# A change to a kernel

A Trainium2 kernel in raw Bass. Each change is traced through the code before it is run; then its result is given, and at the end why.

## The inputs

From the reference program:

~~~python
D_MODEL = 1024
BATCH = 1
SEQ = 512
DEPTH = 2
N_MIXERS = 2
N_A_LAYERS = (DEPTH + 1) // 2
N_B_LAYERS = DEPTH // 2
HG_EXPAND = 128
HG_HEADS = D_MODEL // HG_EXPAND
HG_KDIM = HG_EXPAND
HG_VDIM = D_MODEL // HG_HEADS
HG_CHUNK = 32
ATT_HEAD_DIM = 128
ATT_HEADS = D_MODEL // ATT_HEAD_DIM
DILATED_GROUPS = ((128, 1), (512, 4), (2048, 16))
N_GROUPS = len(DILATED_GROUPS)
ATT_QKV_COLS = N_GROUPS * 3 * ATT_HEADS * ATT_HEAD_DIM
ROPE_THETA = 500000.0
ROPE_DIM = ATT_HEAD_DIM // 4
D_FF = -(-(8 * D_MODEL) // (3 * 256)) * 256
NORM_EPS = 1e-6
ATT_HEADS_2 = 8
ATT_KV_HEADS = 2
ATT_HEAD_DIM_2 = 64
ATT_GROUP = ATT_HEADS_2 // ATT_KV_HEADS
WINDOW = 128
ATT_BLOCK = 128
ROPE_DIM_2 = ATT_HEAD_DIM_2 // 4
M_HEADS = 4
M_QK_DIM = 64
M_V_DIM = 128
M_CHUNK = 64
D_FF_2 = 4 * D_MODEL
EPS = 1e-6
ATT_Q_W = ATT_HEADS_2 * ATT_HEAD_DIM_2
ATT_KV_W = ATT_KV_HEADS * ATT_HEAD_DIM_2
M_QK_W = M_HEADS * M_QK_DIM
M_V_W = M_HEADS * M_V_DIM
D_IN = sum(IN_WIDTHS)
def setup_inputs(seed=0):
    out = dict(first_inputs(seed))
    for name, value in second_inputs(seed + 1).items():
        if name != "x":
            out[name + "_2"] = value
    return out
def setup_inputs(seed=0):
    import zlib
    import numpy as np
    out = dict(_drawn_inputs(seed))
    spreads = {}
    factors = {'norm_mix_2': 6.487,
     'att_q_norm_2': 8.0,
     'att_k_norm_2': 8.0,
     'att_sinks_2': 34.363,
     'm_head_norm_2': 8.0,
     'norm_ffn_2': 3.713}
    for name, (base, spread) in spreads.items():
        noise = np.random.default_rng([zlib.crc32(name.encode()), seed]).standard_normal(out[name].shape)
        drawn = base * np.exp(spread * noise) if base else spread * noise
        out[name] = jnp.asarray(drawn.astype(out[name].dtype))
    for name, factor in factors.items():
        out[name] = (out[name] * factor).astype(out[name].dtype)
    return out
~~~

## The kernel

This version passes the check below. Parts that the changes do not touch are left out, as marked.

~~~python
import concourse.bass as bass
import numpy as np
from concourse import mybir
from contextlib import ExitStack
F32 = mybir.dt.float32
F32R = mybir.dt.float32r
BF16 = mybir.dt.bfloat16
U16 = mybir.dt.uint16
I32 = mybir.dt.int32
ACT = mybir.ActivationFunctionType
ALU = mybir.AluOpType
AX = mybir.AxisListType.X
P = 128
S = 512
D = 1024
KT = D // P
TB = S // P
# ... lines 18 to 20 left out
ATT_HEADS, GROUPS = 8, 3
# ... lines 22 to 25 left out
SW_HEADS, SW_DIM = 8, 64
M_HEADS, M_CHUNK, M_DK = 4, 64, 64
FF2 = 4096
Z = {"q_a": 0, "k_a": 512, "v_a": 640, "q_m": 768, "k_m": 1024, "v_m": 1280, "o_m": 1792, "if": 2304, "gate": 2312}
ADA_BLOCKS = 12
ADA_FIRST = 4
SLOTS = 3
def constants():
# ... lines 34 to 50 left out
    first = {k: np.asarray(v, np.float32) for k, v in f.items()}
# ... lines 52 to 63 left out
    sel4 = np.zeros((P, M_HEADS, P))
    for h in range(M_HEADS):
# ... lines 66 to 89 left out
    return first, second, masks
def pack(parts):
    at, where = 0, {}
    for k, v in parts.items():
        where[k] = (at, at + v.shape[1])
        at += v.shape[1]
    return np.ascontiguousarray(np.concatenate(list(parts.values()), 1)), where
# ... lines 97 to 113 left out
def gemm_plan():
    plan, order = {}, []
    def add(name, blocks, ktiles, evictor):
        chunks = -(-ktiles // 4)
        order.append(name)
        plan[name] = dict(blocks=blocks, chunks=chunks, ktiles=ktiles, evictor=evictor)
    def ffn1(l):
        for half, n in enumerate(FF1_TILES):
            add(f"ffn_in{l}{half}", n // 2, KT, "dve")
# ... lines 123 to 127 left out
    for p in range(4):
        add(f"at_qk{p}", 3, KT, "act")
# ... lines 130 to 149 left out
def build(nc, a, out, where1, where2, where3, stop=None):
    plan, order, n_chunks = gemm_plan()
# ... lines 152 to 157 left out
    def sem(name):
        return ctx.enter_context(nc.semaphore(name))
    with ctx:
# ... lines 161 to 165 left out
        w_hi = [sb(f"w_hi{i}", [P, 4, 512], F32R) for i in range(SLOTS)]
        with ExitStack() as room:
            raw = [sb(f"raw{i}", [P, 4, 512], F32, room) for i in range(SLOTS)]
        w_lo = [sb(f"w_lo{i}", [P, 4, 512], F32R) for i in range(SLOTS)]
# ... lines 170 to 175 left out
        rstd, gbias = last_columns[:, 0:3 * TB].rearrange("p (a j) -> p a j", a=3), last_columns[0:M_HEADS, 12:16]
# ... lines 177 to 191 left out
        with ExitStack() as room:
            at_v = sb("at_v", [P, TB, GROUPS * D], F32, room)
            at_qk = sb("at_qk", [P, 2, 2 * GROUPS, S], F32, room)
        with ExitStack() as room:
            gate = sb("gate", [P, 16, S], F32, room)
            with ExitStack() as sub:
                z_km, z_vm = sb("z_km", [P, TB, 256], F32, sub), sb("z_vm", [P, TB, M_HEADS, P + 1], F32, sub)
                z_om, z_if = sb("z_om", [P, 4, S], F32, sub), sb("z_if", [M_HEADS, 2, S], F32, sub)
                srow = sb("srow", [M_HEADS, 8, 8], F32, sub)
                with ExitStack() as sub2:
                    z_q = sb("z_q", [P, 4, S], F32, sub2)
                    z_v = sb("z_v", [P, TB, P], F32, sub2)
                    sel_r, max_hi, max_lo = (sb(n, [M_HEADS, 512], F32R, sub2) for n in ("sel_r", "max_row_hi", "max_row_lo"))
                with ExitStack() as sub2:
                    m_state = sb("m_state", [P, 7, P + 1], F32, sub2)
                    sb("up_to_64_bytes", [M_HEADS, 8], F32, sub2)
                    decay_hi, decay_lo = (sb(n, [M_HEADS, 512], F32R, sub2) for n in ("decay_row_hi", "decay_row_lo"))
# ... lines 209 to 219 left out
        row = [cosT[0:M_HEADS, :], masks[0:M_HEADS, 2 * S:4 * S].bitcast(F32), sinT[0:M_HEADS, :],
               masks[0:M_HEADS, 0:2 * S].bitcast(F32)]
        mcol, sinks_neg = mod[:, 0:80], mod[:, 80:96]
        z_qm = yT[:, 6:8, :]
        G = ctx.enter_context(nc.psum_tensor("G", [P, 4, 512], F32))
        X = ctx.enter_context(nc.psum_tensor("X", [P, 4, 512], F32))
        s_raw = [sem(f"raw_landed{i}") for i in range(SLOTS)]
# ... lines 227 to 231 left out
        s_ada_first = [[sem(f"first_ada_landed{p}_{i}") for i in range(2)] for p in range(ADA_FIRST)]
# ... lines 233 to 250 left out
        ms = {k: sem("mlstm_" + k) for k in ("softplus", "rows", "rows_exp", "rows_upper", "rows_split", "columns", "columns_copied", "k_transposed", "k_copied", "exponents", "weights_exp",
# ... lines 252 to 263 left out
        rhs_a, rows_b = tmp[:, 0, 0:P], tmp[:, 0, P:2 * P]
        flat = lambda t: t.rearrange("p a s -> p (a s)")
        x_view = flat(yT[:, :, :]).rearrange("p (b n) -> p b n", b=TB)
        Xf = flat(X[:, :, :])
        u_full = flat(n_tokens[:, :, :]).rearrange("p (k s) -> p k s", k=KT)
        out_view = X[:, 2:4, :].rearrange("p b (i c) -> p (b i) c", c=256)
        banks, banksf = (X, G), (Xf, flat(G[:, :, :]))
        LBC, HNG, MHN = 104, 112, 120
        NMIX, NFFN, QN, KN = 64, 80, 96, 98
# ... lines 273 to 278 stand in the diff
        def att_mask(i):
            lo = sum(sum(att_width(j)) + 32 * (j + 1) for j in range(i))
            return lo, lo + att_width(i)[0] + 64 * (i + 1)
        def att_start(t):
            return 18 + 12 * (t // TB) + 3 * (t % TB)
        def att_at(T, after):
            return [t for t in range(ATT_TILES) if att_start(t) + after == T]
        att_last = att_start(ATT_TILES - 1) + 8
        def att_place(b, m):
# ... lines 288 to 309 left out
        def heads_at(T, after):
            return [h for h in range(M_HEADS) if head_start(h) + after == T]
# ... lines 312 to 320 left out
        ON_PE = {1: 2, 2: 2}
        first_raw = [t.rearrange("p (s k n) -> p s k n", s=2, k=4) for t in (flat(hg_q[:, :, :]), flat(hg_f[:, :, :]), flat(hg_v[:, :, :]), flat(hg_g[:, :, :]))]
# ... lines 323 to 335 left out
        def ada_index(name, b):
            first = {"ffn_in00": ADA_FIRST + 7, "ffn_out00": ADA_FIRST + 13, "ffn_in01": ADA_FIRST + 15}
            return first[name] + b if name in first and (name, b) != ("ffn_in00", 0) else None
        TAILS = {"hg_out": "ffn_in00", "ffn_out01": "at_v", "at_out": "ffn_in10", "ffn_out11": "z0",
                 "mo0": "ff_in00", "ff_out01": "z1", "mo1": "ff_in10"}
        HEADS = set(TAILS.values())
        half = [slice(0, 256), slice(256, 512)]
        def half_tile(hf, m):
            return G[:, 2 * hf + m // 2, (m % 2) * 256:(m % 2) * 256 + 256]
        def half_pair(hf, i):
            return G[:, 2 * hf + i, :].rearrange("p (m c) -> p m c", m=2)
        def fold(t):
            return t.rearrange("p (h c) -> p h c", h=2)
        def summed_tile(name, b, m):
            if name in HEADS and b == 0 and name != "at_v":
                return G[:, m // 2::2, (m % 2) * 256:(m % 2) * 256 + 256]
            return fold(G[:, m, :])
# ... lines 353 to 357 left out
                return mix[:, col + k:col + k + 1], mod[:, m + k:m + k + 1]
            c0 = {"ffn_out11": NMIX, "mo0": NFFN, "ff_out01": NMIX + 8, "mo1": NFFN + 8}[name]
            return cols_b[:, c0 + k:c0 + k + 1], None
        def blocks(name):
            return range(plan[name]["blocks"])
        def slot_of(name, b, s):
            g = plan[name]
            return (g["c0"] + b * g["chunks"] + s) % SLOTS
# ... lines 366 to 374 stand in the diff
            if s < g["chunks"] - 1:
                eng.wait_ge(s_inner, g["inner0"] + b * (g["chunks"] - 1) + s + 1)
            else:
                eng.wait_ge(s_tile, g["t0"] + 4 * b + 4)
        def source(name, s, b, k0, k1):
            rows = lambda w: w.rearrange("(t p) n -> p t n", p=P)[:, k0:k1, :]
            one = lambda w, n=512, off=0: [(0, rows(w)[:, :, bass.ds(b * 512 + off, n)])]
            if name == "hg":
                kind, hf = HG[b]
                return [(0, rows(a["hgrn_w_in"][0])[:, :, bass.ds(D * "qfvg".index(kind) + 512 * hf, 512)])]
            if name == "hg_out":
                return one(a["hgrn_w_out"][0])
            if name == "at_out":
                return one(a["attn_w_out"][0])
            if name == "at_v":
                return [(0, rows(a["attn_w_in"][0])[:, :, (b // 2) * 3 * D + 2 * D + (b % 2) * 512:][:, :, 0:512])]
            if name.startswith("at_qk"):
                w, p = rows(a["attn_w_in"][0]).rearrange("p t (g i h n) -> p t g i h n", g=GROUPS, i=3, h=ATT_HEADS), int(name[-1])
                return [(P * m, w[:, :, (4 * b + m) // 2 % 3, m % 2, 2 * p + (4 * b + m) // 6, :]) for m in range(4)]
            if name.startswith("ffn_in"):
                l, base = int(name[-2]), int(name[-1]) * FF1_TILES[0] * P
                w = rows(a["ffn_w_in"][l])
                return [(256 * i, w[:, :, bass.ds(b * 256 + (i * FF1 + base), 256)]) for i in range(2)]
            if name.startswith("ffn_out"):
                return one(a["ffn_w_out"][int(name[-2])])
# ... lines 400 to 406 stand in the diff
            if name.startswith("mo"):
                return one(a["w_out_2"][int(name[-1])])
            if name.startswith("ff_in"):
                return one(a["w_ff1_2"][int(name[-2])], off=int(name[-1]) * 2048)
            return one(a["w_ff2_2"][int(name[-2])])
        def first_row_tile(name):
            if name.startswith("ffn_out"):
                return int(name[-1]) * FF1_TILES[0]
            return int(name[-1]) * 16 if name.startswith("ff_out") else 0
        block = ctx.enter_context(nc.Block())
        @block.sync
        def _(sp):
            def chunk(name, s, b):
# ... lines 420 to 426 stand in the diff
                    for i in range(2):
                        (_, src), = source(name, s, b, k0 + i * nk // 2, k0 + (i + 1) * nk // 2)
                        sp.dma_start(raw[slot][:, i * nk // 2:(i + 1) * nk // 2, 0:src.shape[-1]],
                                     src).then_inc(s_raw[slot], 16)
            sp.dma_start(con1[:, :], a["con1"]).then_inc(s_con1, 16)
            sp.dma_start(x_view, a["x"][0].rearrange("(b p) n -> p b n", p=P)).then_inc(s_x, 16)
            w = a["ada_w"][0].rearrange("(s k p) n -> s p k n", p=P, k=4)
            for p, b in enumerate(FIRST_ADA):
                for i in range(2):
                    sp.dma_start(first_raw[p][:, i, :, :], w[i][:, :, 512 * b:512 * b + 512]).then_inc(s_ada_first[p][i], 16)
                if p == 1:
                    chunk(order[0], 0, 0)
            chunk(order[0], 1, 0)
            chunk(order[0], 0, 1)
            sp.dma_start(mask32[:, :], a["con2"][:, where2["mask32"][0]:where2["mask32"][1]]).then_inc(s_in, 16)
            sp.dma_start(sinks[:, :], a["att_sinks_2"].rearrange("l h -> (l h)").partition_broadcast(P)).then_inc(s_in, 16)
            with nc.allow_non_contiguous_dma(reason="sixteen gate biases"):
                for l in range(2):
                    for i in range(2):
                        sp.dma_start(gbias[:, 2 * l + i:2 * l + i + 1],
                                     a["m_gate_bias_2"][l:l + 1, 4 * i:4 * i + 4].rearrange("o h -> h o")).then_inc(s_in, 16)
            for name in order:
                g = plan[name]
                if name == "at_v":
# ... lines 451 to 453 left out
                    sp.dma_start(flat(selk[:, :, :]), a["con2"][:, where2["selk"][0]:where2["selk"][1]]).then_inc(s_con, 16)
                    sp.dma_start(sinT[:, :].bitcast(I32), a["positions"][0].partition_broadcast(P)).then_inc(s_con, 16)
                if name in ("z0", "z1"):
                    if name == "z0":
                        sp.wait_ge(s_rope1, 1)
                    else:
                        sp.wait_ge(ms["decay"], M_HEADS)
                    sp.dma_start(cosT[:, :], a["con2"][:, where2["cos2"][0]:where2["cos2"][1]]).then_inc(s_con2, 16)
                    sp.dma_start(sinT[:, :], a["con2"][:, where2["sin2"][0]:where2["sin2"][1]]).then_inc(s_con2, 16)
                for b in blocks(name):
                    for s in range(g["chunks"]):
                        c = g["c0"] + b * g["chunks"] + s
                        if c < SLOTS:
                            continue
                        wait_used(sp, c - SLOTS)
                        chunk(name, s, b)
# ... lines 470 to 475 left out
        def _(pool):
# ... lines 477 to 489 left out
        def _(act):
            n = Counts(act)
            sc = nc.scalar
            def split(name, b, s):
# ... lines 494 to 497 left out
                slot = c % SLOTS
                act.wait_ge(s_raw[slot], landed(c))
                nk, w = extent(c)
                sc.copy(w_hi[slot][:, 0:nk, 0:w], raw[slot][:, 0:nk, 0:w]).then_inc(s_hi, 1)
# ... lines 502 to 510 left out
            def evicted(g, b, m, *instructions):
                act.wait_ge(s_tile, b * 4 + (g["t0"] + m + 1))
                for f in instructions[:-1]:
                    f()
                instructions[-1]().then_inc(s_free["act"], 1)
            def nothing(g, b):
                pass
            def pair_summed(g, hf, i):
                if hf == 0:
                    act.wait_ge(s_part, parts[0] + 2 * i + 2)
                else:
                    act.wait_ge(s_tile, g["t0"] + 4 + 2 * i + 2)
            parts = [0]
            def norm_tail(name):
# ... lines 525 to 531 left out
                for m in range(4):
# ... lines 533 to 535 left out
                    else:
                        act.wait_ge(s_tile, g["t0"] + m + 1)
                        src = G[:, m, :]
# ... lines 539 to 543 left out
                def deviation(hf):
                    n.take(s_sqd)
                    j = slice(2 * hf, 2 * hf + 2)
                    n.give(sc.activation(rstd[:, 0, j], X[:, 0 if first_norm_of[0] else 2, j], ACT.Sqrt, bias=EPS, scale=1.0 / D), s_std)
# ... lines 548 to 558 left out
                def y_out(hf, ms):
                    for m in ms:
                        ins = sc.activation(yT[:, 4 + m, half[hf]], half_tile(hf, m), ACT.Identity, scale=mix[:, c0 + 12 + m:c0 + 13 + m])
# ... lines 562 to 565 left out
                def y_scale(k, cols):
                    n.give(sc.activation(yT[:, k, cols], yT[:, k, cols], ACT.Identity, scale=mix[:, c0 + 8 + k:c0 + 9 + k]), s_yout)
# ... lines 568 to 578 left out
                def u_hi_of(hf, k):
                    n.take(s_n)
                    shift = affine(name, k)[1]
                    if shift is None:
                        ins = sc.copy(u_hi[:, k, half[hf]], yT[:, k, half[hf]])
                    else:
                        ins = sc.activation(u_hi[:, k, half[hf]], yT[:, k, half[hf]], ACT.Identity, bias=shift)
# ... lines 586 to 664 left out
                parts[0] += 4
# ... lines 666 to 672 left out
            rows = [(rows_b[0:64, :], a["norm_g"].rearrange("l q (c p) -> (l q c) p", p=P)),
                    (rows_b[64:80, :], a["norm_mix_2"].rearrange("l (c p) -> (l c) p", p=P)),
                    (rows_b[80:96, :], a["norm_ffn_2"].rearrange("l (c p) -> (l c) p", p=P))]
            for r0, nm in ((QN, "att_q_norm_2"), (KN, "att_k_norm_2")):
                rows += [(rows_b[r0:r0 + 2, 64 * i:64 * i + 64], a[nm]) for i in range(2)]
            for dst, src in rows:
# ... lines 679 to 686 left out
            n.give(sc.activation(rstd[:, 0, :], stat[:, 0:TB], ACT.Sqrt, bias=EPS, scale=1.0 / D), st["std"])
            n.take(st["rstd"])
            for j in range(TB):
                n.give(sc.activation(n_tokens[:, j, :], x_view[:, j, :], ACT.Identity, scale=rstd[:, 1, j:j + 1]), st["x_normed"])
            def first_w(s):
                act.wait_ge(s_raw[s], 32)
                sc.copy(w_hi[s][:, :, :], raw[s][:, :, :]).then_inc(s_hi, 1)
            for k in (3, 2, 0, 1):
                n.take(st["normed_transposed"])
                n.give(sc.copy(tmp[:, k, :], X[:, k, :]), st["normed_copied"])
            first_w(0)
            for k in range(4, KT):
                n.take(st["normed_transposed"])
                sc.copy(tmp[:, k, :], G[:, k - 4, :]).then_inc(s_free["act"], 1)
            act.wait_ge(s_free["act"], 4)
            n.own(st["normed_copied"])
            for k in range(KT):
                if k % 4 == 0:
                    n.take(st["mix"])
                kw = dict(scale=mix[:, k:k + 1], bias=mod[:, k:k + 1])
                sc.activation(u_full[:, k, :], tmp[:, k, :], ACT.Identity, **kw)
                n.give(sc.activation(u_hi[:, k, :], tmp[:, k, :], ACT.Identity, **kw), s_uhi)
# ... lines 709 to 713 left out
            def hgrn(T):
                Dc, Di = (lambda h: hg_g[:, h % 4, :]), (lambda h: hg_g[:, 4 + h % 4, :])
                for hf in range(2):
# ... lines 717 to 724 left out
                    elif T == HG_LOGS[hf][1]:
# ... lines 726 to 728 left out
                        for h in range(4 * hf, 4 * hf + 4):
                            n.give(sc.activation(hg_f[:, h, :], hg_f[:, h, :], ACT.Ln, scale=lbc[:, 1, h:h + 1], bias=lbc[:, 0, h:h + 1]), hs["logs"])
# ... lines 731 to 734 left out
                for h in [h for h in range(HG_HEADS) if hg_back(h) == T]:
                    n.take(hs["transposed"])
                    n.give(sc.activation(hg_q[:, h, :], X[:, 1, :], ACT.Identity, scale=cols_a[:, HNG + h:HNG + h + 1]), hs["scaled"])
                for h in hg_at(T, 0):
                    n.take(hs["k_end_transposed"])
                    n.give(sc.copy(tmp[:, 1, :], X[:, 3, :]), hs["k_end_copied"])
                for h in hg_at(T, 3):
# ... lines 742 to 746 left out
                    n.give(sc.activation(rstd[:, 0, :], stat[:, 0:TB], ACT.Sqrt, bias=EPS, scale=1.0 / P), hs["std"])
            def hg_evict(b, m):
                kind, hf = HG[b]
                if kind == "q":
                    evicted(plan["hg"], b, m, lambda: sc.activation(hg_q[:, 4 * hf + m, :], G[:, m, :], ACT.Silu))
                elif kind == "f":
                    evicted(plan["hg"], b, m, lambda: sc.copy(hg_f[:, 4 * hf + m, :], G[:, m, :]))
                elif kind == "v":
                    evicted(plan["hg"], b, m, lambda: sc.copy(hg_v[:, m, 512 * hf:512 * hf + 512], G[:, m, :]))
                else:
                    if (hf, m) == (0, 0):
                        n.take(hs["ready"], 4)
                    evicted(plan["hg"], b, m, lambda: sc.activation(hg_g[:, 4 * hf + m, :], G[:, m, :], ACT.Silu))
# ... lines 760 to 771 left out
            def hg_upper(ks):
                for k in ks:
                    n.take(hs["done"])
                    n.give(sc.copy(u_hi[:, k, :], hg_g[:, k, :]), s_uhi)
            def attention(T):
                for t in att_at(T, 2):
# ... lines 778 to 780 left out
                    if i < TB - 1:
                        sc.copy(pt[:, 0:w0], X[:, 2, 0:w0])
                        ins = sc.copy(pt[0:32 * (i + 1), w0:w0 + 256], X[0:32 * (i + 1), 2, w0:w0 + 256])
                    else:
                        ins = sc.copy(pt, X[:, 2, :])
                    ins.then_inc(at["copied"], 1)
                for t in att_at(T, 1):
                    w = sum(att_width(t % TB)) + 32 * (t % TB + 1)
                    act.wait_ge(at["maximum"], t + 1)
                    c = 4 * (t % 2)
                    sc.activation(att_p[t % 2][:, 0:w], X[:, t % 2, 0:w], ACT.Exp, bias=stat[:, c + 1:c + 2], scale=ATT_SCALE,
                                  accum_out=stat[:, c + 2:c + 3]).then_inc(at["weights"], 1)
                for t in att_at(T, 7):
                    if t % TB == TB - 1:
                        h = t // TB
                        act.wait_ge(at["output_transposed"], h + 1)
                        sc.copy(yT[:, h, :].rearrange("p (i a r) -> p i a r", i=TB, r=4), X[:, 3, :].rearrange("p (i r a) -> p i a r", i=TB, r=4)).then_inc(at["done"], 1)
                        n.made(at["done"], 1)
            def attention_tick(T):
# ... lines 800 to 802 left out
                if 0 <= p < 4 and s == 1:
                    g = plan[f"at_qk{p}"]
# ... lines 805 to 807 left out
                    evicted(g, b, m, lambda: sc.copy(at_qk[:, par, place, :], G[:, m, :]))
                p, tau = divmod(T, ATT_TICKS)
                b, s, m = tau // 8, tau % 8 // 4, tau % 4
                if p < 4 and m == 2:
                    split(f"at_qk{p}", b, s)
# ... lines 813 to 817 left out
                for k in ks:
                    act.wait_ge(at["done"], k + 1)
                    n.own(at["done"])
                    n.give(sc.copy(u_hi[:, k, :], yT[:, k, :]), s_uhi)
            def window_keys(T, l):
# ... lines 823 to 825 left out
                elif T in (12, 13):
                    i = 2 * (T - 12)
                    n.take(ws["q_sums"])
                    n.give(sc.activation(tmp[:, i:i + 2, :], X[:, i:i + 2, :], ACT.Sqrt, bias=EPS, scale=1.0 / SW_DIM), ws["q_std"])
# ... lines 830 to 832 left out
                elif T == 16:
                    n.take(ws["k_sums"])
                    n.give(sc.activation(tmp[:, 4, :], X[:, 0, :], ACT.Sqrt, bias=EPS, scale=1.0 / SW_DIM), ws["k_std"])
                elif T == 24:
                    n.take(ws["k_spread"])
                    n.take(ws["q_scaled"])
                    n.give(sc.copy(tmp[:, 0:2, :], X[:, 0:2, :]), ws["k_ready"])
            def window(T, l):
                for u in win_at(T, 4):
                    n.take(ws["transposed"])
                    w = 2 * P * len(keys_of(u % 4))
                    n.give(sc.copy(win_pt[u % 2][:, 0:w], X[:, 2, 0:w]), ws["copied"])
                for u in win_at(T, 1):
                    c = 12 * (u % 2)
                    n.take(ws["maximum"])
                    for a_ in range(2):
                        sc.activation(win_p[u % 2][:, 256 * a_:256 * a_ + 256], X[:, a_, 0:256], ACT.Exp,
                                      bias=stat[:, c + 2 + a_:c + 3 + a_], scale=SW_DIM ** -0.5, accum_out=stat[:, c + 4 + a_:c + 5 + a_])
                    n.give(sc.activation(stat[:, c + 6:c + 8], stat[:, c + 6:c + 8], ACT.Exp), ws["weights"])
                for u in win_at(T, 6):
                    if u % 4 == 3:
                        n.take(ws["output"])
                        n.give(sc.copy(yT[:, u // 4, :], X[:, 3, :]), ws["done"])
            def m_gates(T):
                if T == 41:
                    act.wait_ge(s_free["act"], z_freed[0])
                    n.give(sc.activation(row[0], z_if[:, 1, :], ACT.Abs), s_act)
# ... lines 860 to 862 left out
                    n.give(sc.activation(row[0], row[0], ACT.Ln, bias=1.0), ms["softplus"])
                elif T == 51:
                    n.take(ms["rows"])
# ... lines 866 to 869 left out
                elif T == 53:
                    sc.copy(sel_r[:, :], sel4[0:M_HEADS, :])
                    n.give(sc.copy(max_hi[:, :], row[2]), ms["rows_upper"])
                elif T == 58:
                    n.own(ms["rows_exp"])
                    n.give(sc.copy(decay_hi[:, :], row[0]), ms["rows_upper"])
            z_freed = [0]
            def gate_sigmoids(T, l):
                if T == 64:
                    act.wait_ge(s_free["act"], plan[f"zg{l}"]["mine"] + 8)
                    n.give(sc.activation(z_om[:, :, :], z_om[:, :, :], ACT.Sigmoid), s_gate)
# ... lines 881 to 887 left out
            def mlstm(T):
                for pr in range(2):
                    if T == 61 + pr:
                        n.take(ms["k_transposed"])
                        n.give(sc.copy(tmp[:, (4, 6)[pr], :], X[:, 1 + pr, :]), ms["k_copied"])
                for h in heads_at(T, 1):
                    n.take(ms["exponents"])
                    for j in range(TB):
                        ins = sc.activation(tmp[:, (0, 5)[h % 2], blk(j)], X[:, 0, blk(j)], ACT.Exp, bias=mcol[:, 4 * j + h:4 * j + h + 1])
# ... lines 897 to 904 left out
            def z_ticks(l):
                z_freed[0] = plan[f"z{l}"]["mine"] + 20
                for T in range(8, Z_TICKS):
# ... lines 908 to 912 left out
                    if T == BR_TICK - 3:
                        act.wait_ge(s_inner, plan[f"zg{l}"]["inner0"] + plan[f"zg{l}"]["blocks"])
                        act.wait_ge(ws["done"], n.given[ws["done"]])
                        for k in range(4):
                            n.give(sc.copy(u_hi[:, k, :], yT[:, k, :]), s_uhi)
# ... lines 918 to 928 left out
            def m_split(T):
                for k in M_SPLIT.get(T, ()):
                    n.take(ms["done"])
                    n.give(sc.copy(u_hi[:, k, :], yT[:, k, :]), s_uhi)
            def z_evict(l, kind, b, m):
                g = plan[f"{kind}{l}"]
                if kind == "zg":
                    evicted(g, b, m, lambda: sc.copy(gate[:, b * 4 + m, :], G[:, m, :]))
# ... lines 937 to 957 stand in the diff
                    hg_ticks()
                elif name in TAILS:
                    norm_tail(name)
                elif name.startswith("ffn_in"):
                    def gates(g, b):
                        for m in range(2):
                            act.wait_ge(s_tile, b * 4 + (g["t0"] + m + 1))
                            act.wait_ge(s_free["dve"], b * 4 + (g["mine"] - 1 + m))
                            sc.activation(fold(silu_g[:, m, :]), summed_tile(name, b, m), ACT.Silu).then_inc(s_silu, 1)
                        for m in range(2):
                            act.wait_ge(s_free["dve"], b * 4 + (g["mine"] + 3 + m))
                            sc.copy(hid_hi[:, b * 2 + m, :], hid_f[:, m, :]).then_inc(s_fhi, 1)
# ... lines 970 to 972 left out
                elif name == "at_v":
                    linear(name, lambda g, b: [evicted(g, b, m, lambda: sc.copy(at_v[:, m, b * 512:b * 512 + 512], G[:, m, :])) for m in range(4)])
# ... lines 975 to 978 left out
                    n.give(sc.activation(cosT[:, :], tmp[:, 3, :], ACT.Sin, scale=-1.0, bias=float(np.pi / 2)), a2d)
                elif name.startswith("at_qk"):
# ... lines 981 to 985 left out
                elif name.startswith("z"):
                    n.take(d2a)
                    linear(name, lambda g, b: [evicted(g, b, m, lambda: sc.copy(fold(z_q[:, m, :]), summed_tile(name, b, m))) for m in range(4)], bs=range(1))
                    z_ticks(int(name[-1]))
                elif name.startswith("br"):
                    def mixed_hi(g, b):
                        for k in range(4 * (b - 2), 4 * (b - 1)) if b >= 2 else ():
                            n.take(d2a)
                            n.give(sc.copy(mx_hi[:, k, :], gate[:, k, :]), s_uhi)
                    linear(name, mixed_hi, bs=range(2, 4))
                elif name.startswith("ff_in"):
                    gff = n.at(s_ff)
                    def relu2(g, b):
                        def hi(m):
                            act.wait_ge(s_ff, b * 4 + (gff + 2 + m + 1))
                            sc.copy(ff_hi[:, b * 4 + m, :], sq_f[:, m % 2, :]).then_inc(s_fhi, 1)
                        for m in range(4):
                            act.wait_ge(s_ff, b * 4 + (gff + m + 1))
                            evicted(g, b, m, lambda: sc.activation(fold(relu_f[:, m % 2, :]), summed_tile(name, b, m), ACT.Relu))
# ... lines 1005 to 1011 left out
            for k in range(KT):
                act.wait_ge(s_back, k + 1)
                sc.copy(x_view[:, :, blk(k)], X[:, :, blk(k % 4)]).then_inc(s_res, 1)
        @block.vector
        def _(dve):
# ... lines 1017 to 1022 left out
            def split(name, b, s):
# ... lines 1024 to 1027 left out
                slot = c % SLOTS
# ... lines 1029 to 1045 left out
            def evicted(g, b, m, f):
                dve.wait_ge(s_tile, b * 4 + (g["t0"] + m + 1))
                f().then_inc(s_free["dve"], 1)
            def nothing(g, b):
                pass
            def ada_products(i, parts=range(2)):
                acc = accs[:, i % 2, :]
                for s in parts:
# ... lines 1054 to 1065 left out
            def first_products(p, ks):
                first = ON_PE.get(p, 0)
                for k in ks:
                    if k % 4 == 0 or k == first:
                        dve.wait_ge(s_ada_first[p][k // 4], 16)
                    src, c = first_raw[p][:, k // 4, k % 4, :], cond[:, k:k + 1]
                    if k == first:
# ... lines 1073 to 1076 left out
                    ins.then_inc(s_astep, 1 + first if k == first else 1)
# ... lines 1078 to 1090 left out
            def first_h(k):
                n.take(st["x_transposed"])
                n.give(v.tensor_copy(hT[:, k, :], (G[:, k, :] if k < 4 else X[:, k % 2, :])), s_h)
# ... lines 1094 to 1097 left out
            parts = [0]
            def boundary(name):
# ... lines 1100 to 1105 left out
                for m in range(4):
                    if c0 is None:
                        evicted(g, 0, m, lambda: tt(hT[:, m, :], hT[:, m, :], G[:, m, :], ALU.add))
                    elif summed:
                        evicted(g, 0, m, lambda: tt(yT[:, m, :], yT[:, m, :], G[:, m, :], ALU.add))
                    else:
                        n.take(s_first)
                        evicted(g, 0, m, lambda: ts(yT[:, m, :], G[:, m, :], mix[:, c0 + 8 + m:c0 + 9 + m], None, ALU.mult))
# ... lines 1114 to 1141 left out
                def y_summed(hf, i):
                    k = slice(4 + 2 * i, 6 + 2 * i)
                    if hf == 0:
                        dve.wait_ge(s_part, parts[0] + 2 * i + 2)
# ... lines 1146 to 1152 left out
                def added_sum(hf, i):
                    k = slice(4 + 2 * i, 6 + 2 * i)
                    if hf == 0:
                        dve.wait_ge(s_part, parts[0] + 2 * i + 2)
# ... lines 1157 to 1265 left out
                parts[0] += 4
# ... lines 1267 to 1314 left out
            def hgrn(T):
                chunks = lambda t: t.rearrange("p (n c) -> p n c", c=HG_CHUNK)
                by4 = lambda t: t.rearrange("p (j c) -> p j c", j=TB)
                for i, (first, second, summed) in HG_ADA.items():
# ... lines 1319 to 1356 left out
                for i, (first, second, summed) in HG_ADA.items():
                    if T in (first, second):
                        ada_products(i, (0,) if T == first else (1,))
# ... lines 1360 to 1407 left out
            def rope(x, rot, mask, parts, tiles):
                wide = lambda t: t[0:parts, :].unsqueeze(1).broadcast_to([parts, tiles, S])
# ... lines 1410 to 1413 left out
            def attention(T):
                for t in att_at(T, 0):
                    w = sum(att_width(t % TB)) + 32 * (t % TB + 1)
# ... lines 1417 to 1425 left out
            def rotation(p, b, j, part):
# ... lines 1427 to 1430 left out
                if part == 0:
                    dve.wait_ge(s_free["act"], plan[f"at_qk{p}"]["mine"] + 4 * b + 2 * j + 2)
# ... lines 1433 to 1710 left out
        def _(pe):
# ... lines 1712 to 1732 left out
            def plain(name, b, x_hi, x_lo, tiles, x0, chunks, ms=range(4), tick=None):
                g = plan[name]
                for s in chunks:
                    slot = slot_of(name, b, s)
                    pe.wait_ge(s_lo, b * g["chunks"] + (g["c0"] + s + 1))
                    nk = min(4, g["ktiles"] - 4 * s)
                    w, xs = (w_hi[slot], w_lo[slot]), (x_hi, x_lo)
                    for m in ms:
# ... lines 1741 to 1748 left out
                        last_k = g["ktiles"] - 1
                        for part in (spec if isinstance(spec, list) else [None]):
                            for k in range(nk):
# ... lines 1752 to 1755 left out
                                for iw, ix in PASSES:
                                    first = kk == 0 and (iw, ix) == (0, 0) and (part is None or part is spec[0])
# ... lines 1758 to 1770 left out
            def last_k_apart(name, b, x_hi, x_lo, x0, tick):
# ... lines 1772 to 1775 left out
                def step(m, k):
                    if m == 0:
                        pe.wait_ge(split_done, base + x0(b) + k + 1)
                    for iw, ix in PASSES:
                        ins = mm(G[:, m, :], w[iw][:, k, blk(m)], xs[ix][:, x0(b) + k, :], start=(k, iw, ix) == (0, 0, 0), stop=(k, iw, ix) == (3, 1, 0),
# ... lines 1781 to 1791 left out
            def half_step(name, hf, s, m, k, b, x_hi, x_lo):
                g, slot, kk = plan[name], slot_of(name, b, s), 4 * s + k
                w, xs = (w_hi[slot], w_lo[slot]), (x_hi, x_lo)
                for iw, ix in PASSES:
                    ins = mm(half_tile(hf, m), w[iw][:, k, m * P:m * P + P], xs[ix][:, kk, half[hf]],
                             start=m % 2 == 0 and kk == 0 and (iw, ix) == (0, 0), stop=kk == g["ktiles"] - 1 and (iw, ix) == (1, 0),
                             skip_group_check=True)
                return ins
            def tail(name, x_hi, x_lo):
# ... lines 1801 to 1813 left out
                for hf in range(2):
                    for s in (s0, s0 + 1):
                        if hf == 0:
                            pe.wait_ge(s_lo, g["c0"] + g["chunks"] + s + 1)
                        for m in range(4):
                            if s == 0 and m % 2 == 0:
                                pe.wait_ge(s_free["dve"], g["mine"] + 2 * hf + m // 2 + 1)
                            for k in range(min(4, g["ktiles"] - 4 * s)):
# ... lines 1822 to 1877 left out
            def head(name, x_hi, x_lo, tiles):
# ... lines 1879 to 1883 left out
                for hf in range(2):
# ... lines 1885 to 1887 left out
                    for s in range(2):
# ... lines 1889 to 1892 left out
                        for k in range(4):
                            kk = 4 * s + k
                            pe.wait_ge(s_u, base + 8 * hf + kk + 1)
                            for m in range(2 * hf, 2 * hf + 2) if by_token else range(4):
                                if by_token:
                                    for iw, ix in PASSES:
                                        ins = mm(G[:, m, :], xs[ix][:, kk, blk(m)], w[iw][:, k, :], start=kk == 0 and (iw, ix) == (0, 0),
# ... lines 1900 to 1945 left out
            def x_transposed(k):
                transposes(G[:, k, :] if k < 4 else X[:, k % 2, :], lambda j: x_view[:, j, blk(k)], TB, st["x_transposed"])
# ... lines 1948 to 1957 left out
            def first_block(x_hi, x_lo):
                def step(s, m, k):
                    w, xs = (w_hi[s], w_lo[s]), (x_hi, x_lo)
                    for iw, ix in PASSES:
                        ins = mm(G[:, m, :], w[iw][:, k, blk(m)], xs[ix][:, 4 * s + k, :], start=(s, k, iw, ix) == (0, 0, 0, 0),
# ... lines 1963 to 1997 left out
            for j in range(TB):
                n.take(st["x_normed"])
                for k in (3, 2, 0, 1, 4, 5, 6, 7):
                    if j == 0 and k in (0, 5, 6, 7):
                        n.take(s_h)
                    ins = tr((X if k < 4 else G)[:, k % 4, blk(j)], n_tokens[:, j, blk(k)], ident)
# ... lines 2004 to 2013 left out
            def hgrn(T):
                for i, (first, second, summed) in HG_ADA.items():
# ... lines 2016 to 2025 left out
                for h in hg_at(T, 1):
# ... lines 2027 to 2030 left out
                    back = sum(hg_back(e) < T for e in range(HG_HEADS))
# ... lines 2032 to 2054 left out
            def attention(T):
# ... lines 2056 to 2063 left out
                for t in att_at(T, 0):
# ... lines 2065 to 2071 left out
                    q, k = (lambda g: at_qk[:, h % 2, 2 * g, :]), (lambda g: at_qk[:, h % 2, 2 * g + 1, :])
# ... lines 2073 to 2131 left out
            def window(T):
                for u in win_at(T, 5):
# ... lines 2134 to 2138 left out
                    for j, kb in enumerate(keys):
                        for a_ in range(2):
                            ins = mm(X[64 * a_:64 * a_ + 64, 3, blk(i)], z_v[:, kb, 64 * kv:64 * kv + 64], win_pt[u % 2][:, blk(a_ * len(keys) + j)],
# ... lines 2142 to 2159 left out
                for u in win_at(T, 3):
                    cur = (0, 1) if u % 4 else (1,)
                    n.take(ws["normalized"])
                    for j, c in enumerate([2 * a_ + k for a_ in range(2) for k in cur]):
                        ins = tr(X[:, 2, blk(j)], win_p[u % 2][:, blk(c)], ident)
                    n.give(ins, ws["transposed"])
            def gate_columns(T):
                if T != 59:
                    return
                gi = z_if[:, 0, :]
# ... lines 2170 to 2175 left out
                for h in range(M_HEADS):
                    ins = mm(X[:, 0, 32 + 8 * h:40 + 8 * h], sel4[0:4, blk(h)], srow[:, 6, :], start=False, stop=True, skip_group_check=True)
                n.give(ins, ms["columns"])
            def mlstm(T):
# ... lines 2180 to 2185 left out
                for h in heads_at(T, 4):
# ... lines 2187 to 2189 left out
                    for j in range(TB):
                        mm(out_view[:, j, 0:P + 1], W[:, blk(j)], z_vm[:, j, h, :], start=j % 2 == 0, stop=False, skip_group_check=True)
# ... lines 2192 to 2216 left out
                for h in heads_at(T, 2):
# ... lines 2218 to 2222 left out
                    for c in range(7):
                        r = slice(64 * (c % 2), 64 * (c % 2) + 64)
                        bank, i = m_bank(c)
                        ins = mm(X[:, bank, (P + 1) * i:(P + 1) * (i + 1)], tmp[r, 3, blk(c // 2)], z_vm[r, c // 2, h, :],
# ... lines 2227 to 2233 left out
            operand = {}
            def u_ready():
                operand[name] = (s_u, n.at(s_u))
                n.skip(s_u, KT * (2 if name in HEADS else 1))
            n.skip(s_fr, 2)
            fr = [0]
            def token_tiles(b, m):
                return [(m, (0, 512), (0, 512))]
# ... lines 2242 to 2256 stand in the diff
                    pe.wait_ge(s_res, k)
                for j in range(TB):
                    ins = tr(X[:, j, blk(k % 4)], hT[:, k, blk(j)], ident)
                ins.then_inc(s_back, 1)
            def result_tick(t):
                k = {24: 0, 25: 1, 26: 2, 27: 3, 30: 4, 31: 5}.get(t)
                if k is not None:
                    result_tile(k)
            for name in order:
# ... lines 2266 to 2273 left out
                elif name.startswith("ffn_in"):
# ... lines 2275 to 2285 left out
                elif name.startswith("at_qk"):
# ... lines 2287 to 2315 left out
NAMES = ["x", "c", "positions", "ada_w", "ada_b", "norm_g", "hgrn_w_in", "hgrn_lower_bounds", "hgrn_norm_g",
         "hgrn_w_out", "attn_w_in", "attn_w_out", "ffn_w_in", "ffn_w_out", "norm_mix_2", "w_in_2", "att_q_norm_2",
         "att_k_norm_2", "att_sinks_2", "m_gate_bias_2", "m_head_norm_2", "w_att_branch_2", "w_m_branch_2",
         "w_out_2", "norm_ffn_2", "w_ff1_2", "w_ff2_2"]
def make(nc, inputs, stop=None):
    first, second, m = constants()
    con1, where1 = pack(first)
# ... lines 2323 to 2339 left out
~~~

## The check

Each version is built for the chip and then run in the instruction-level simulator with its race detector on. The run must end, and the outputs must be finite and agree with the reference within bounds. A version can fail by a data race, a semaphore race, a deadlock, NaN or inf, wrong values, a read of memory that it has not written, or a refusal by the build. The simulator fills memory that was never written with NaN and refuses most reads of bytes that still belong to an earlier tile. The race detector takes semaphore waits and drains, with what follows from them, as order. Queue order serves between TensorE's matmuls and transposes, except in the row-tile case below; on another engine it does not order a compute instruction's write after an earlier compute instruction's read, whatever the distance. It also counts as data races, when nothing orders them, two engines on one PSUM bank and 32-partition quadrant, reads included; two matmuls from different row tiles of one tiling mode into one bank and quadrant; and two Pool instructions in which different Q7 cores both read or both write the same 16 partitions, the cores being counted from each operand's start partition. A wait on an engine's compute instruction covers its earlier compute instructions. Most reads of SBUF or PSUM bytes last written under another tensor's name are refused, padding included.

## Change 1, to the kernel above

~~~diff
--- before.py
+++ after.py
@@ -273,6 +273,10 @@
         A1, C1, A2, C2 = 0, 8, 16, 24
         blk = lambda j: slice(j * P, (j + 1) * P)
         PASSES = ((0, 0), (0, 1), (1, 0))
+        GATE_AT = 32
+        z_run = lambda *parts: [(sum(n for _, n in parts[:i]), first, n) for i, (first, n) in enumerate(parts)]
+        Z_COLUMNS = (z_run((Z["q_a"], 512)), z_run((Z["k_a"], P), (Z["o_m"], P), (Z["q_m"], 256)), z_run((Z["k_m"], 512)),
+                     z_run((Z["v_m"] + 256, 256), (Z["v_a"], P)), z_run((Z["o_m"] + P, 3 * P + M_HEADS)) + [(3 * P + GATE_AT, Z["if"] + M_HEADS, M_HEADS)])
         ATT_TILES, ATT_TICKS = ATT_HEADS * TB, 24
         def att_width(i):
             return (256 if i else P), 32 * (i + 1)
@@ -366,9 +370,14 @@
         where_chunk = [(name, b, s) for name in order for b in range(plan[name]["blocks"]) for s in range(plan[name]["chunks"])]
         def extent(c):
             name, b, s = where_chunk[c]
-            return min(4, plan[name]["ktiles"] - 4 * s), 264 if name in ("z0", "z1") and b == 4 else 512
+            return min(4, plan[name]["ktiles"] - 4 * s), max(at_ + n for at_, _, n in Z_COLUMNS[b]) if name in ("z0", "z1") else 512
         def landed(c):
-            return sum(64 if where_chunk[e][0].startswith("at_qk") else 32 for e in range(c % SLOTS, c + 1, SLOTS))
+            return sum(16 * transfers(where_chunk[e]) for e in range(c % SLOTS, c + 1, SLOTS))
+        def transfers(chunk):
+            name, b, s = chunk
+            if name in ("z0", "z1"):
+                return max(2, len(Z_COLUMNS[b]))
+            return 4 if name.startswith("at_qk") else 2
         def wait_used(eng, c):
             name, b, s = where_chunk[c]
             g = plan[name]
@@ -400,7 +409,8 @@
             if name.startswith("zg"):
                 return one(a["w_in_2"][int(name[-1])], off=Z["gate"])
             if name.startswith("z"):
-                return one(a["w_in_2"][int(name[-1])], n=512 if b < 4 else 264)
+                w = rows(a["w_in_2"][int(name[-1])])
+                return [(at_, w[:, :, first:first + n]) for at_, first, n in Z_COLUMNS[b]]
             if name.startswith("br"):
                 w = a["w_att_branch_2" if b < 2 else "w_m_branch_2"][int(name[-1])]
                 return [(0, rows(w)[:, :, (b % 2) * 512:(b % 2) * 512 + 512])]
@@ -420,7 +430,7 @@
                 g = plan[name]
                 nk, k0 = min(4, g["ktiles"] - 4 * s), first_row_tile(name) + 4 * s
                 slot = slot_of(name, b, s)
-                if name.startswith(("at_qk", "ffn_in")):
+                if name.startswith(("at_qk", "ffn_in")) or name in ("z0", "z1") and len(Z_COLUMNS[b]) > 1:
                     for col, src in source(name, s, b, k0, k0 + nk):
                         sp.dma_start(raw[slot][:, 0:nk, col:col + src.shape[-1]], src).then_inc(s_raw[slot], 16)
                 else:
@@ -937,21 +947,20 @@
                 elif b == 1 and m == 0:
                     evicted(g, b, 0, lambda: sc.copy(z_k[:, 0, :], G[:, 0, :]))
                 elif b == 1 and m == 1:
-                    evicted(g, b, 1, lambda: sc.copy(flat(z_v[:, :, :]), G[:, 1, :]))
+                    evicted(g, b, 1, lambda: sc.copy(z_om[:, 0, :], G[:, 1, :]))
                 elif b == 1:
                     evicted(g, b, m, lambda: sc.copy(z_qm[:, m - 2, :], G[:, m, :]))
                 elif b == 2:
                     evicted(g, b, m, lambda: sc.copy(z_km[:, m, :], G[:, m, 0:256]),
                             lambda: sc.copy(z_vm[:, m, 0:2, 0:P], G[:, m, 256:512].rearrange("p (h d) -> p h d", h=2)))
-                elif b == 3 and m < 2:
-                    evicted(g, b, m, *[lambda j=j: sc.copy(z_vm[:, 2 * m + j, 2:4, 0:P], G[:, m, 256 * j:256 * j + 256].rearrange("p (h d) -> p h d", h=2))
-                                       for j in range(2)])
                 elif b == 3:
-                    evicted(g, b, m, lambda: sc.copy(z_om[:, m - 2, :], G[:, m, :]))
-                elif m < 2:
-                    evicted(g, b, m, lambda: sc.copy(z_om[:, 2 + m, :], G[:, m, :]))
+                    evicted(g, b, m, lambda: sc.copy(z_vm[:, m, 2:4, 0:P], G[:, m, 0:256].rearrange("p (h d) -> p h d", h=2)),
+                            lambda: sc.copy(z_v[:, m, :], G[:, m, 256:256 + P]))
+                elif m < 3:
+                    evicted(g, b, m, lambda: sc.copy(z_om[:, 1 + m, :], G[:, m, :]))
                 else:
-                    evicted(g, b, m, lambda: sc.activation(z_if[:, m - 2, :], G[0:4, m, :], ACT.Identity, bias=gbias[:, 2 * l + m - 2:2 * l + m - 1]))
+                    evicted(g, b, m, *[lambda i=i: sc.activation(z_if[:, i, :], G[GATE_AT * i:GATE_AT * i + M_HEADS, m, :], ACT.Identity, bias=gbias[:, 2 * l + i:2 * l + i + 1])
+                                       for i in range(2)])
             for name in order:
                 l = int(name[-2]) if name.startswith(("ffn", "ff_")) else 0
                 if name == "hg":
@@ -2242,15 +2251,11 @@
             def value_tiles(b, m):
                 return [(m if b < 2 else slice(m, S, 4), (0, 512), (0, 512))]
             def z_tiles(b, m):
-                if b == 1 and m == 1:
-                    return [(j, (P, 2 * P), (j * P, (j + 1) * P)) for j in range(TB)]
                 if b == 2:
                     return [(m, (0, 512), (0, 512))]
-                if b == 3 and m < 2:
-                    return [(2 * m + j, (0, 256), (256 * j, 256 * j + 256)) for j in range(2)]
-                if b == 4 and m >= 2:
-                    return (256 + 4 * (m - 2), 260 + 4 * (m - 2))
-                return None
+                if b == 3:
+                    return [(m, (0, 3 * P), (0, 3 * P))]
+                return (3 * P, 3 * P + GATE_AT + M_HEADS) if (b, m) == (4, 3) else None
             def result_tile(k):
                 pe.wait_ge(s_free["dve"], plan[order[-1]]["mine"] + k + 1)
                 if k:
~~~

### Trace

1. Hunks in order.
- H1 adds `GATE_AT = 32`, `z_run` and `Z_COLUMNS`: per block of z0/z1, triples (column in the slot, column of `w_in_2`, width).
- H2 changes the width in `extent` for z chunks; `landed` now sums `16 * transfers`, on `s_raw[slot]`.
- H3: `source` for z returns one piece per triple.
- H4: `chunk` issues one DMA per piece into `raw[slot]` when a z block has several pieces.
- H5: `z_evict` on ScalarE: new targets `z_om`, `z_vm`, `z_v`, `z_if`; reads of `G` banks 0 to 3.
- H6: `z_tiles` on TensorE: new specs for b = 1, 3, 4.

2. `Z_COLUMNS` by hand.
- b0: (0, 0, 512).
- b1: (0, 512, 128), (128, 1792, 128), (256, 768, 256).
- b2: (0, 1024, 512).
- b3: (0, 1536, 256), (256, 640, 128).
- b4: (0, 1920, 388), (416, 2308, 4).
Weight columns covered: 0:512, 512:640, 640:768, 768:1024, 1024:1536, 1536:1792, 1792:1920, 1920:2308, 2308:2312. Each of the 2312 columns before "gate" appears once. In b4, 1920 + 384 = 2304 = `Z["if"]`, so slot columns 384:388 hold the four input gates and 416:420 the four forget gates.

3. Semaphore counts. Do the increments of 16 match `landed`? b0 and b2 have one piece, take the else branch `for i in range(2)`, and issue 2 DMAs; `transfers` gives max(2, 1) = 2. b1 issues 3 DMAs and gives 3. b3 and b4 issue 2 and give 2. Names `zg0`, `zg1` are not in `("z0", "z1")` and return 2, as the old 32. `at_qk` returns 4, the old 64. So a b1 chunk raises its slot's semaphore by 48, and `act.wait_ge(s_raw[slot], landed(c))` waits for the full sum. In the else branch `(_, src), = source(...)` unpacks one element, with `at_` = 0. The next DMA into the slot follows `wait_used(sp, c - SLOTS)`, so two chunks do not fill one count. No mismatch.

4. `extent` widths. b0: 512. b1: max(128, 256, 512) = 512. b2: 512. b3: max(256, 384) = 384. b4: max(388, 420) = 420. KT = 8 gives chunks s = 0, 1 with nk = 4.

5. What `split` reads against what the DMAs write: `sc.copy(w_hi[slot][:, 0:nk, 0:w], raw[slot][:, 0:nk, 0:w])`. b1 writes 0:128, 128:256, 256:512, all of w = 512. b3 writes 0:256 and 256:384, all of w = 384. b4 writes 0:388 and 416:420, yet the copy reads 0:420. Columns 388:416, 28 per k-row, are written by no DMA of this chunk. Who wrote them last, and under which name?

6. Earlier chunks of the same slot. Chunk c of (z, 4, s) uses the slot of c − 3: c0 + 8 − 3 = c0 + 5 is (b2, s1), and c0 + 9 − 3 = c0 + 6 is (b3, s0). (b2, s1) wrote all 512 columns in four k-rows. (b3, s0) wrote 0:384 only; its predecessor c0 + 3, (b1, s1), wrote 256:512. So 388:416 hold finite weights DMA'd under the name `raw{slot}`, and those DMAs were waited for by earlier `landed` waits on ScalarE, which precede this copy.

7. Is `raw` aliased? `raw` is allocated inside `with ExitStack() as room:`, which closes at once, and the next line is `w_lo = [sb(f"w_lo{i}", [P, 4, 512], F32R) for i in range(SLOTS)]`, with the same shape and count. The freed room is the space `w_lo` then takes; the file uses this idiom for overlays throughout (`at_v`/`gate`, `z_q`/`m_state`). The wait `wait_used(sp, c - SLOTS)` agrees: the refill of `raw[slot]` waits on `s_inner` or `s_tile`, the TensorE's use of the chunk, which is needed because TensorE reads `w_lo[slot]` from those same bytes. So step 6 needs correcting: after each DMA the VectorE `split` writes the low part of the weights over the slot. TensorE reads `w = (w_hi[slot], w_lo[slot])`, so that write is under the name `w_lo{slot}`.

8. Last writer of columns 388:416. For (b4, s0): the split of (b2, s1) has w = 512, and TensorE read `w_lo` over 0:512 for the spec `(m, (0, 512), (0, 512))`, so those bytes were last written as `w_lo`. The DMAs of b4 rewrite 0:388 and 416:420 as `raw`, and leave the gap. For (b4, s1): the split of (b3, s0) covers 0:384; the gap was last written by the split of (b1, s1), again as `w_lo`. In the passing code b4 had `n=264` and width 264, with no gap; every read of `raw` lay inside that chunk's DMAs. The body of the VectorE `split` is left out, but the printed matmul operand requires the `w_lo` write. The check refuses most reads of bytes last written under another tensor's name, padding included. The ScalarE copy for (z0, 4, 0) reads such bytes through `raw`, on every schedule.

9. Remaining places: tiles and evictions. b1 m1 returns None, a feature-major tile of slot columns 128:256, which are o_m 0:128, copied to `z_om[:, 0, :]`. b3 gives token tile m over 384 columns: 0:256 are v_m heads 2 and 3 into `z_vm[:, m, 2:4, 0:P]`, and 256:384 are v_a into `z_v[:, m, :]`; shapes [128, 2, 128] and [128, 128] agree, and 384 fits one bank. b4 m0 to m2 fill `z_om[:, 1:4, :]`. Each (b, m) still makes one `evicted` call, so `s_free["act"]` still rises by 20 over z, matching `plan[f"z{l}"]["mine"] + 20`.

10. Gate tile. (4, 3) returns (384, 420): 36 output partitions of `G[:, 3, :]`. Partitions 0:4 are input gates, 32:36 forget gates, and 4:32 are products of stale finite data that no printed line reads. The activation for i = 1 reads `G[32:36, 3, :]`, writes `z_if[:, 1, :]` at partition 0, with bias at partition 0. Partition 32 is a quadrant start. The Trainium skill does not say whether ScalarE accepts this shift of start partition; no finding rests on it.

11. Moved writes. `z_v` is now written at b3 rather than b1. Its readers are the `window` matmuls, whose ticks and waits are left out. `z_om[:, 0, :]` is written at b1 rather than b3; for z1 its earlier readers in layer 0 finish before the mixer output and feed-forward on which z1's input depends. The sigmoid at T = 64 waits for `zg` evictions, which come after all of z.

12. Weighing. Counts, shapes and values hold. The later write of `z_v` is a possible race on unprinted lines, and the partition shift an unsupported possibility of refusal. The certain fault is the read of `raw[slot][:, 0:4, 388:416]` in ScalarE's `split` for block 4 of z0: the bytes are shared with `w_lo` and last written under that name. The run is expected to stop there on a read of another tile's data.

Verdict before the run: it reads memory that it has not written, or goes out of bounds (chance of passing: 14 in 100).

### Result

The version read memory that it had not written, or went out of bounds.

~~~text
RuntimeError: Attempt to read data for sbuf tensor raw1 (id: 16) accessed memory that's potentially conflicting with
  - w_lo1 (line 157, 
~~~

## Trying a fix

Step 8 found it: `raw1` (id 16) is the tensor read, and `w_lo1` the name on the bytes of columns 388:416; line 157 goes with `w_lo1`, and the message is cut there. A repair must write that gap as `raw`; widening block 4's first piece serves both splits.

~~~diff
--- before.py
+++ after.py
@@ -277,5 +277,5 @@
         z_run = lambda *parts: [(sum(n for _, n in parts[:i]), first, n) for i, (first, n) in enumerate(parts)]
         Z_COLUMNS = (z_run((Z["q_a"], 512)), z_run((Z["k_a"], P), (Z["o_m"], P), (Z["q_m"], 256)), z_run((Z["k_m"], 512)),
-                     z_run((Z["v_m"] + 256, 256), (Z["v_a"], P)), z_run((Z["o_m"] + P, 3 * P + M_HEADS)) + [(3 * P + GATE_AT, Z["if"] + M_HEADS, M_HEADS)])
+                     z_run((Z["v_m"] + 256, 256), (Z["v_a"], P)), z_run((Z["o_m"] + P, 3 * P + GATE_AT), (Z["if"] + M_HEADS, M_HEADS)))
         ATT_TILES, ATT_TICKS = ATT_HEADS * TB, 24
         def att_width(i):
~~~

The first piece now fills slot columns 0:416 from weights 1920:2336, and the second starts at 416, so all 420 columns are written as `raw`. Two DMAs, `landed` and `extent` stay as they were. Partitions 4:32 of the gate tile become unused products of finite weights. The remaining risk is a fault hidden so far: the later write of `z_v` against left-out waits in `window`, or the read of `G` at partition 32. Chance of passing: 76 in 100.

The patched version passed the check.

The run confirms that writing columns 388:416 as `raw` cures the refused read; the patched version was not run on a chip. "Serves both splits" leans on the left-out VectorE `split`. The message names the two tensors and no columns; that the patch differs only in writing 388:416 ties it to them. "A repair must write that gap as `raw`" was too strict: by the code, splits that copy only 0:388 and 416:420 would also avoid the refused read (not run). The patch adds no wait and no DMA, and keeps the whole change; its price is 28 more weight columns per row, whose products go unused. The moved `z_v` and gate reads passed with the rest, not alone.

## Why change 1 failed

The rule comes from the check: most reads of bytes last written under another tensor's name are refused. In the kernel before the change, block 4 loaded and read the same 264 columns, so no gap arose.

By the code only the checker objects: each output partition comes from its own stationary column, and `wait_used` plus `landed`, with TensorE's wait on `s_lo`, order the read after the old write (not run on a chip). The patch therefore changes no value that a printed line goes on to use.

The trace in hindsight. Steps 5, 7 and 8 decided it. Step 6 was false in "DMA'd under the name `raw{slot}`": the last writer was `w_lo`, as step 7 corrected. Step 8 inferred that write from the matmul operand, the VectorE `split` being left out; the message confirms the name. Step 11 rested on left-out `window` waits and on an unprinted order of `zg`. The patched version keeps the later `z_v` write and the activation reading partitions 32:36 into partitions 0:4, so build and simulator accept both; the chip is not settled by that.

To carry over. When a change splits a staging load into pieces at chosen offsets, compare the union of the pieces with the width that the consumer copies. Where the buffer is overlaid by another tensor, a gap holds that tensor's bytes if it was written there since the last load that covered the gap.
